# A change to a kernel

A Trainium2 kernel in raw Bass. Each change is traced through the code before it is run; then its result is given, and at the end why.

## The inputs

From the reference program:

~~~python
D_MODEL = 1024
BATCH = 1
SEQ = 256
DEPTH = 2
N_MEM = 256
BRANCH_WIDTH = 512
N_BRANCH = 3
MLA_HEADS = 8
MLA_NOPE = 64
MLA_ROPE = 32
MLA_QK = MLA_NOPE + MLA_ROPE
MLA_V = BRANCH_WIDTH // MLA_HEADS
Q_RANK = 384
KV_RANK = 256
ROPE_THETA = 10000.0
Q_BLOCK = 128
SG_CHUNK = 128
SG_GROUPS = 4
SG_WIDTH = BRANCH_WIDTH
X_HEADS = 4
X_HEAD_DIM = BRANCH_WIDTH // X_HEADS
D_FF = 2688
N_EXPERTS = 8
TOP_K = 2
D_FF_EXPERT = 3584
N_DENSE = (DEPTH + 1) // 2
N_MOE = DEPTH // 2
EPS = 1e-6
P_DQ = Q_RANK
P_DKV = KV_RANK
P_KR = MLA_ROPE
P_SG = 2 * SG_WIDTH
P_XQ = X_HEADS * X_HEAD_DIM
P_GATE = N_BRANCH * D_MODEL
P_TOTAL = P_DQ + P_DKV + P_KR + P_SG + P_XQ + P_GATE
SPLITS = [P_DQ, P_DQ + P_DKV, P_DQ + P_DKV + P_KR, P_DQ + P_DKV + P_KR + P_SG,
          P_DQ + P_DKV + P_KR + P_SG + P_XQ]
kernel_name = 'hybrid_mla_sgmlp_mem_moe_encoder'
~~~

The reference program's inputs, by name, type and shape:

~~~text
x: float32 [1, 256, 1024]
mem: float32 [1, 256, 1024]
positions: int32 [1, 256]
g_mix: float32 [2, 1024]
w_in: float32 [2, 1024, 5280]
g_q: float32 [2, 384]
g_kv: float32 [2, 256]
w_uq: float32 [2, 384, 768]
w_uk: float32 [2, 256, 512]
w_uv: float32 [2, 256, 512]
g_sg: float32 [2, 512]
w_s: float32 [2, 4, 128, 128]
b_s: float32 [2, 4, 128]
g_mem: float32 [1024]
w_mkv: float32 [2, 1024, 1024]
w_br: float32 [2, 3, 512, 1024]
b_gate: float32 [2, 3, 1024]
w_out: float32 [2, 1024, 1024]
g_ffn: float32 [2, 1024]
dense_w1: float32 [1, 1024, 2688]
dense_w3: float32 [1, 1024, 2688]
dense_w2: float32 [1, 2688, 1024]
w_router: float32 [1, 1024, 8]
moe_w1: float32 [1, 8, 1024, 3584]
moe_w3: float32 [1, 8, 1024, 3584]
moe_w2: float32 [1, 8, 3584, 1024]
g_final: float32 [1024]
~~~

## The kernel

This version passes the check below. Parts that the changes do not touch are left out, as marked.

~~~python
from contextlib import ExitStack
import numpy as np
import concourse.bass as bass
from concourse import mybir
F32 = mybir.dt.float32
F32R = mybir.dt.float32r
I32 = mybir.dt.int32
U32 = mybir.dt.uint32
ALU = mybir.AluOpType
ACT = mybir.ActivationFunctionType
AX_X = mybir.AxisListType.X
P = 128
CAP = 128
# ... lines 14 to 19 stand in the diff
EPS = 1e-6
TWO_PI = 6.283185307179586
# ... lines 22 to 24 left out
def plan_psum(depth, heads, x_heads, fcd, nblk):
    groups, used, turn = {}, [0] * 8, [0]
    def take(name, bank=None, among=(0, 1, 2, 3, 6, 7)):
        if bank is None:
            bank = among[turn[0] % len(among)]
# ... lines 30 to 39 stand in the diff
            take(("mv", l, t))
        for n in range(4):
            take(("nT", 3 * l + 1, n))
        for name in ("cq", "ckv", "sv", "su", "qx"):
            for t in range(2):
                take((name, l, t))
# ... lines 46 to 55 stand in the diff
            if step[0] != "O":
                take((step[0], l) + step[1:])
# ... lines 58 to 99 left out
def mixer_steps(heads, x_heads):
    steps = []
    fill = [(n, d) for n in (1, 2) for d in range(8)]
# ... lines 103 to 122 left out
def build(nc, x, mem, positions, g_mix, w_in, g_q, g_kv, w_uq, w_uk, w_uv, g_sg, w_s, b_s, g_mem,
          w_mkv, w_br, b_gate, w_out, g_ffn, dense_w1, dense_w3, dense_w2, w_router, moe_w1, moe_w3,
          moe_w2, g_final, out):
    DEPTH, D, PT = w_in.shape
    SEQ = x.shape[1]
    QR, KVR = g_q.shape[1], g_kv.shape[1]
    SG = g_sg.shape[1]
    G = w_s.shape[1]
    NBR, BW = w_br.shape[1], w_br.shape[2]
    NOPE, ROPE, H, XH = 64, 32, 8, 4
    QK = NOPE + ROPE
    FD, FE, NE = dense_w1.shape[2], moe_w1.shape[3], moe_w1.shape[1]
    T, KD = SEQ // P, D // P
    KB = BW // P
    FCD, FCM = FD // P, FE // P
    BD, BM = 2, 4
    ND, NM = -(-FCD // BD), FCM // BM
# ... lines 140 to 144 left out
    JOBS = NE * (-(-SEQ // CAP))
# ... lines 146 to 148 left out
    with ExitStack() as ctx:
        def sb(name, shape, dt=F32):
            return ctx.enter_context(nc.sbuf_tensor(name, shape, dt))
        def sem(name):
            return ctx.enter_context(nc.semaphore(name))
# ... lines 154 to 160 left out
        hn = sb("hn", [P, T, D])
        hT = [sb(f"hT_{i}", [P, KD, SEQ], F32R) for i in ("hi", "lo")]
        mT = [sb(f"mT_{i}", [P, KD, SEQ], F32R) for i in ("hi", "lo")]
        yT = [sb(f"yT_{i}", [P, 2, KB, SEQ], F32R) for i in ("hi", "lo")]
        cqkv = sb("cqkv", [P, T, QR + KVR + ROPE])
        cT = sb("cT", [P, 5, SEQ])
        sgv = sb("sgv", [P, T * SG])
        qxT = sb("qxT", [P, XH, SEQ])
        mkT = sb("mkT", [P, XH, SEQ])
        mv = sb("mv", [P, T, BW])
        pbuf = sb("pbuf", [P, T * D])
        ident = sb("ident", [P, P])
        lower = sb("lower", [P, P])
# ... lines 174 to 181 stand in the diff
        pos_f = sb("pos_f", [P, T])
        cos_t = sb("cos_t", [P, T, ROPE // 2])
        sin_t = sb("sin_t", [P, T, ROPE // 2])
        sumsq = sb("sumsq", [P, 12])
        rin = sb("rin", [P, 10])
# ... lines 187 to 193 left out
        wrt = sb("wrt", [P, KD, NE])
# ... lines 195 to 209 left out
        v_sb = scratch[:, 3072:3072 + T * BW].rearrange("p (t c) -> p t c", t=T)
# ... lines 211 to 220 left out
        sv = sgv[:, :].rearrange("p (t c) -> p t c", t=T)
        bs_row = hn[:, 0, 0:G * P]
        ws_raw = hn[:, 1, 0:G * P].rearrange("p (g j) -> p g j", g=G)
        wsT = hn[:, 1, G * P:].rearrange("p (g j) -> p g j", g=G)
        sig = cT[:, 0:2, :]
        ang = qxT[:, 0, 0:4 * T * ROPE // 2].rearrange("p (n t r) -> p n t r", n=4, t=T)
# ... lines 227 to 232 stand in the diff
        silu_m = junk.rearrange("p (n s) -> p n s", n=2)
# ... lines 234 to 248 stand in the diff
        ws_in = sem("ws_in")
        row_in = sem("row_in")
        pos_in = sem("pos_in")
        router_in = sem("router_in")
        gf_in = sem("gf_in")
        stored = sem("stored")
        raw_in = [sem(f"raw_in{i}") for i in range(RAW)]
        hi_ready = sem("hi_ready")
        lo_ready = sem("lo_ready")
        pool_step = sem("pool_step")
        consts = sem("consts")
# ... lines 260 to 268 left out
        vn_ready = sem("vn_ready")
# ... lines 270 to 276 left out
        silu_ready = sem("silu_ready")
        gap_ready = sem("gap_ready")
# ... lines 279 to 284 stand in the diff
        y_final = sem("y_final")
        def rows(w, c0, c1, r0=0, r1=None):
            r1 = w.shape[0] if r1 is None else r1
            return w[r0:r1, c0:c1].rearrange("(k p) c -> p k c", p=P)
        pieces, nth_piece = [], {}
        turn = 0
        def piece(key, slots, *parts, split=True, slot=None):
            nonlocal turn
            n_split = sum(1 for p in pieces if p[3] is not None)
            if slot is None:
                slot = turn % slots
                turn += 1
            nth_piece[key] = len(pieces)
            pieces.append((key, slot, parts, n_split if split else None))
        for l in range(DEPTH):
# ... lines 300 to 327 left out
            if l % 2 == 0:
                j = l // 2
                for b in range(ND + 1):
                    if b < ND:
                        z = min((b + 1) * BD * P, FD)
                        for name, w in (("w1", dense_w1), ("w3", dense_w3)):
                            piece((name, l, b), RAW, rows(w[j], b * BD * P, z))
                    if b:
# ... lines 336 to 341 stand in the diff
            if b:
                e_pieces += [("w2", b - 1, 0), ("w2", b - 1, 1)]
        e_pieces += [("w2", NM - 1, 0), ("w2", NM - 1, 1)]
# ... lines 345 to 351 stand in the diff
        def floats(n):
            return sum(src.shape[1] * src.shape[2] for src in pieces[n][2])
# ... lines 354 to 357 left out
        def full(eng, name, j=0):
            reached(eng, name, j)
            return banks[groups[name].bank]
        def read(eng, name, j=0):
            g = groups[name]
            eng.wait_ge(bank_free[g.bank], g.use + g.per * j)
        def free(ins, name):
            ins.then_inc(bank_free[groups[name].bank], 1)
# ... lines 366 to 373 left out
        def room(name, after=0):
            limit = marks[name][0] + after
            for m, n in enumerate(split_order):
                key, slot = pieces[n][:2]
                old = [("piece",) + pieces[split_order[m - SPLIT]][0]] if m >= SPLIT else []
                for q in range(n - 1, -1, -1):
                    if pieces[q][1] == slot:
                        if pieces[q][3] is None:
                            old.append(pieces[q][0])
                        break
                if slot >= MIX_RAW:
                    old.append(("o", key[1], T - 1))
                if any(marks[o][0] >= limit for o in old):
                    return m
# ... lines 388 to 407 stand in the diff
                           allow_small_or_imprecise_dtypes=True).then_inc(consts, 1)
            nc.gpsimd.iota(iota_e[:, :], pattern=[[1, NE]], base=0, channel_multiplier=0,
                           allow_small_or_imprecise_dtypes=True).then_inc(consts, 1)
            nc.gpsimd.memset(rank[:, :, :], -1.0).then_inc(consts, 1)
            nc.gpsimd.memset(comb[:, :, :], 0.0).then_inc(consts, 1)
        N_CONST = 6
        @block.tensor
        def _(pe):
            count, recording = 0, True
            def mark(ins, *names):
                nonlocal count
                count += 1
                ins.then_inc(products, 1)
                if recording:
                    for name in names:
                        marks[name] = [count, 0]
            def claim(name, j=0):
                g = groups[name]
                if g.use > 1:
                    pe.wait_ge(bank_free[g.bank], g.use - 1 + g.per * j)
                return banks[g.bank]
            def acc(bank, lhs, rhs, n):
                for k in range(n):
                    ins = nc.tensor.matmul(bank, lhs(k), rhs(k), start=(k == 0), stop=(k == n - 1))
                return ins
# ... lines 433 to 440 left out
            def weight(key, k):
                n = nth_piece[key]
                m = pieces[n][3]
                pe.wait_ge(lo_ready, m + 1)
                size = floats(n)
                return [w[:, m % SPLIT, 0:size].rearrange("p (k c) -> p k c", k=k) for w in (whi, wlo)]
            def raw_weight(key):
                n = nth_piece[key]
                raw_wait(pe, n)
                return raw[:, pieces[n][1], :]
# ... lines 451 to 459 stand in the diff
                    for t in range(T):
                        a = c * SEQ + t * P
                        ins = nc.tensor.transpose(b[:, a:a + P], src[:, t, tok(2 * n + c)], ident[:, :])
# ... lines 463 to 474 left out
            for l in range(DEPTH):
# ... lines 476 to 492 left out
                def transposed(name, src, norm=None):
                    for n in range(2):
                        w = weight((name, l, n), KD)
                        b = claim((name, l, n))
                        for c in range(2):
                            ins = acc3(b[:, c * SEQ:(c + 1) * SEQ], lambda a, k: w[a][:, k, tok(c)],
                                       lambda a, k: src[a][:, k, :], range(KD), True, True,
                                       None if n or c else norm)
# ... lines 501 to 506 stand in the diff
                token_major("cq", hT, 3 * l + 1)
                token_major("ckv", hT)
                token_major("sv", hT)
# ... lines 510 to 515 left out
                mark(ins, ("wsT", l))
                for t in range(T):
                    read(pe, ("ckv", l, t))
# ... lines 519 to 524 stand in the diff
                    w = raw_weight(("uq", l, n))[:, 0:3 * 384].rearrange("p (k c) -> p k c", k=3)
                    for t in range(T):
                        b = claim(("q", l, t, n))
# ... lines 528 to 530 left out
                for i, name in enumerate(("k", "v")):
                    for t in range(T):
# ... lines 533 to 545 stand in the diff
                    b = claim(name)
                    ins = acc3(b[:, 0:SEQ], lambda a, k: wg[a][:, k, tok(d % 2)], lambda a, k: hT[a][:, k, :],
                               range(KD), True, True)
# ... lines 549 to 561 left out
                for step in steps:
# ... lines 563 to 597 left out
                    elif kind in ("qT", "kT"):
# ... lines 599 to 601 left out
                        src = q_sb if kind == "qT" else k_sb
# ... lines 603 to 635 left out
                for n in range(2):
                    for k in range(2):
                        if n == 0:
                            pe.wait_ge(merged, KD * l + KD // 2 * (k + 1))
# ... lines 640 to 651 left out
                if l % 2 == 0:
                    def up(b_):
                        w1, w3 = weight(("w1", l, b_), KD), weight(("w3", l, b_), KD)
                        last = min(BD, FCD - b_ * BD) - 1
# ... lines 656 to 667 left out
                    def down(b_):
                        m = min(BD, FCD - b_ * BD)
                        w2 = weight(("w2", l, b_), m)
# ... lines 671 to 689 left out
            pe.wait_ge(router_in, 16)
# ... lines 691 to 699 left out
            pe.wait_ge(consts, N_CONST)
# ... lines 701 to 705 left out
            nc.tensor.matmul(b[:, 2 * NE:3 * NE], ones[:, :], mask[:, 0, :], start=True, stop=False)
            ins = nc.tensor.matmul(b[:, 2 * NE:3 * NE], ones[:, :], mask[:, 1, :], start=False, stop=True)
            mark(ins, ("rank", l))
# ... lines 709 to 716 stand in the diff
            def job(j):
                def e_weight(kind, b_, half):
                    i = e_at[kind, b_, half]
                    pe.wait_ge(lo_ready, E0 + i + 1 + PER_E * j)
# ... lines 721 to 735 left out
                def down(b_):
                    read(pe, ("eT", b_), j)
                    for half in range(2):
                        w = e_weight("w2", b_, half)
                        for n in range(2):
                            if b_ == 0 and half == 0:
                                claim(("ey", n), j)
                            last = b_ == NM - 1 and half == 1
# ... lines 744 to 751 left out
                for b_ in range(NM):
# ... lines 753 to 755 left out
                    up("w3", "e3", b_)
# ... lines 757 to 763 stand in the diff
                pe.wait_ge(sel_ready, j + 2)
# ... lines 765 to 768 left out
                read(pe, ("selT", 0), j)
                for n in range(2):
# ... lines 771 to 778 stand in the diff
                job(j)
# ... lines 780 to 788 left out
        def _(sp):
            last_in = {}
            def wait_slot(slot, scratch):
                if slot in last_in:
                    old = pieces[last_in[slot]]
                    if old[3] is None:
                        reached(sp, old[0])
                    else:
# ... lines 797 to 803 stand in the diff
                wait_slot(slot, key[1] if slot >= MIX_RAW and n_split is not None else None)
                offset = 0
                for src in parts:
                    chunks, width = src.shape[1], src.shape[2]
                    dst = raw[:, slot, offset:offset + chunks * width].rearrange("p (k c) -> p k c", k=chunks)
# ... lines 809 to 857 stand in the diff
                nonlocal n_hi
                for m in range(n_hi, m_end):
                    n = split_order[m]
                    raw_wait(act, n)
                    if m >= SPLIT:
                        reached(act, ("piece",) + pieces[split_order[m - SPLIT]][0])
                    nc.scalar.activation(whi[:, m % SPLIT, 0:floats(n)], raw[:, pieces[n][1], 0:floats(n)],
                                         ACT.Copy).then_inc(hi_ready, 1)
                n_hi = max(n_hi, m_end)
# ... lines 867 to 877 left out
            def norm_hi(i, dst, gain):
                for n in range(4):
                    b = full(act, ("nT", i, n))
                    for c in range(2):
                        k = 2 * n + c
                        ins = nc.scalar.activation(dst[0][:, k, :], b[:, c * SEQ:(c + 1) * SEQ], ACT.Copy,
                                                   scale=cols[:, gain + k:gain + k + 1])
                    ins.then_inc(hT_hi, 1)
# ... lines 886 to 898 stand in the diff
                        if l:
# ... lines 900 to 954 left out
                def unit_tanh(n, d):
# ... lines 956 to 962 left out
                    nc.scalar.activation(sig[:, u % 2, :], b[:, 0:SEQ], ACT.Tanh, scale=0.5,
                                         bias=half_gate[:, c:c + 1]).then_inc(tanh_ready, 1)
                own_squares()
                for step in steps:
# ... lines 967 to 987 left out
                    elif kind == "mo":
                        b = full(act, name)
                        nc.scalar.activation(yT[0][:, 1, step[1], :], b[:, 0:SEQ], ACT.Copy).then_inc(y_hi, 1)
# ... lines 991 to 997 left out
                for n in range(2):
                    hi_parts(room(("oT", l, n)))
                    b = full(act, ("oT", l, n))
                    nc.scalar.activation(yT[0][:, 0, 2 * n:2 * n + 2, :].rearrange("p h s -> p (h s)"), b[:, :],
                                         ACT.Copy).then_inc(y_hi, 1)
# ... lines 1003 to 1012 left out
                hi_parts(room(("out", l, 1, 1), 1))
# ... lines 1014 to 1020 stand in the diff
                            norm_hi(3 * l + 3, mT, c_of["mem"])
                        hi_parts(room(("up", l, c)))
# ... lines 1023 to 1028 stand in the diff
            def rows_T(name, n, j):
                b = full(act, name, j)
                for c in range(4):
                    ins = nc.scalar.activation(hselT[0][:, n, c * CAP:(c + 1) * CAP], b[:, c * CAP:(c + 1) * CAP],
                                               ACT.Copy, scale=cols[:, gain + 4 * n + c:gain + 4 * n + c + 1])
                ins.then_inc(rows_hi, 1)
# ... lines 1035 to 1041 stand in the diff
                        act.wait_ge(raw_in[i % RAW], 16 * (PER_E // RAW) * j + (e_base[i % RAW] + 16 * (i // RAW + 1)))
                        reached(act, ("e_piece",) + e_pieces[i - SPLIT], j if i >= SPLIT else j - 1)
                        nc.scalar.activation(whi[:, (E0 + i) % SPLIT, :], raw[:, i % RAW, :],
                                             ACT.Copy).then_inc(hi_ready, 1)
                    n_hi = max(n_hi, i_end)
                def hidden_hi(b_):
                    hi_parts(job_room(("eT", b_)))
                    b = full(act, ("eT", b_), j)
                    nc.scalar.activation(gated_m[0][:, b_ % 2, :], b[:, :], ACT.Copy).then_inc(g_hi, 1)
                for b_ in range(NM):
# ... lines 1052 to 1060 left out
                    else:
                        hi_parts(job_room(("selT", 0)))
# ... lines 1063 to 1075 stand in the diff
            overflow = act.value_load(more[0:1, 0:1], min_val=0, max_val=1)
            with act.If(overflow > 0):
# ... lines 1078 to 1083 left out
        def _(dve):
# ... lines 1085 to 1106 left out
            n_lo = 0
            def lo_parts(m_end):
                nonlocal n_lo
                for m in range(n_lo, m_end):
                    n = split_order[m]
                    size = floats(n)
                    dve.wait_ge(hi_ready, m + 1)
                    V.tensor_tensor(wlo[:, m % SPLIT, 0:size], raw[:, pieces[n][1], 0:size],
                                    whi[:, m % SPLIT, 0:size].bitcast(F32), ALU.subtract).then_inc(lo_ready, 1)
                n_lo = max(n_lo, m_end)
            def normalise(i, t):
                row_scale(i, t)
                V.tensor_scalar(hn[:, t, :], x_sb[:, t, :], rin[:, 6 + t:7 + t], None, ALU.mult).then_inc(hn_ready, 1)
            def normalise_memory():
                for t in range(T):
                    V.tensor_scalar(hn[:, t, :], hn[:, t, :], rin[:, 8 + t:9 + t], None, ALU.mult).then_inc(hn_ready, 1)
            def norm_lo(i, dst, gain):
                for n in range(4):
                    b = full(dve, ("nT", i, n))
                    dve.wait_ge(hT_hi, 4 * i + n + 1)
                    for c in range(2):
                        k = 2 * n + c
                        ins = V.scalar_tensor_tensor(out=dst[1][:, k, :], in0=b[:, c * SEQ:(c + 1) * SEQ],
# ... lines 1130 to 1146 stand in the diff
            for t in range(T):
                link(V.tensor_scalar(ang[:, 0, t, :], inv_freq[:, :], pos_f[:, t:t + 1], None, ALU.mult))
# ... lines 1149 to 1167 left out
            for l in range(DEPTH):
# ... lines 1169 to 1195 left out
                V.tensor_copy(nr[:, 0, 0:4], rin[:, 0:4]).then_inc(lat_inv, 1)
# ... lines 1197 to 1200 left out
                for t in range(T):
                    V.tensor_scalar(sv[:, t, :], sv[:, t, :], rin[:, 4 + t:5 + t], None,
                                    ALU.mult).then_inc(vn_ready, 1)
# ... lines 1204 to 1209 left out
                for n in range(3):
                    lo_parts(room(("cT", l, n)))
                    b = full(dve, ("cT", l, n))
                    for c in range(2 if n < 2 else 1):
                        k = 2 * n + c
# ... lines 1215 to 1224 stand in the diff
                for t in range(T):
                    lo_parts(room(("sg", l, t)))
# ... lines 1227 to 1233 left out
                for t in range(T):
                    read(dve, ("sg", l, t))
                    u = uT[:, :, t * P:(t + 1) * P]
# ... lines 1237 to 1242 stand in the diff
                    for t in range(T):
                        shape = [P, heads, h2]
# ... lines 1245 to 1259 left out
                def unit_merge(n, d):
# ... lines 1261 to 1273 left out
                    if n == 0:
                        link(V.tensor_copy(mT[0][:, d, :], mixT[:, d, :]))
                        V.tensor_tensor(mT[1][:, d, :], mixT[:, d, :], mT[0][:, d, :].bitcast(F32),
                                        ALU.subtract).then_inc(merged, 1)
                for step in steps:
# ... lines 1279 to 1282 left out
                    if kind in ("ms", "as"):
# ... lines 1284 to 1288 left out
                        V.tensor_scalar(nmax[:, nth % 2, :], rmax[:, nth % 2, :], -(XS if kind == "ms" else QS), None,
                                        ALU.mult).then_inc(max_ready, 1)
# ... lines 1291 to 1330 left out
                for n in range(2):
# ... lines 1332 to 1334 left out
                    part = [v[:, 0, 2 * n:2 * n + 2, :].rearrange("p h s -> p (h s)") for v in yT]
# ... lines 1336 to 1349 left out
                lo_parts(room(("out", l, 1, 1), 1))
                norm_lo(3 * l + 2, hT, c_of["ffn"] + l * KD)
# ... lines 1352 to 1358 stand in the diff
                            norm_lo(3 * l + 3, mT, c_of["mem"])
                        lo_parts(room(("up", l, c)))
                        dve.wait_ge(silu_ready, c + 1)
                        b = banks[groups["up", l, c].bank]
                        g = g32_d[:, c % 2, :]
                        part = [v[:, c // BD % 2, c % BD, :] for v in gated_d]
# ... lines 1365 to 1370 stand in the diff
            read(dve, ("logits", l))
            for t in range(T):
# ... lines 1373 to 1375 left out
            V.tensor_tensor(gap[:, 0, :], top_v[:, :, 1], top_v[:, :, 0], ALU.subtract).then_inc(gap_ready, 1)
            dve.wait_ge(consts, N_CONST)
# ... lines 1378 to 1403 left out
            V.tensor_scalar(more[:, :], most[:, 0:1], float(CAP), None, ALU.is_gt).then_inc(flag_ready, 1)
# ... lines 1405 to 1409 left out
            def rows_T(name, n, j, nth):
                b = full(dve, name, j)
                dve.wait_ge(rows_hi, nth)
                for c in range(4):
                    part = [v[:, n, c * CAP:(c + 1) * CAP] for v in hselT]
# ... lines 1415 to 1420 left out
            select(0)
# ... lines 1422 to 1428 stand in the diff
                        s = (E0 + i) % SPLIT
                        dve.wait_ge(hi_ready, PER_E * j + (E0 + i + 1))
                        V.tensor_tensor(wlo[:, s, :], raw[:, i % RAW, :], whi[:, s, :].bitcast(F32),
                                        ALU.subtract).then_inc(lo_ready, 1)
                    n_lo = max(n_lo, i_end)
                def hidden_lo(b_):
                    lo_parts(job_room(("eT", b_)))
                    b = full(dve, ("eT", b_), j)
                    dve.wait_ge(g_hi, NM * j + (b_ + 1))
                    free(V.tensor_tensor(gated_m[1][:, b_ % 2, :], b[:, :], gated_m[0][:, b_ % 2, :].bitcast(F32),
                                         ALU.subtract), ("eT", b_))
                for b_ in range(NM):
# ... lines 1441 to 1447 left out
                    if b_ == 1:
                        full(dve, ("selT", 0), j)
                        V.tensor_copy(cur[:, 0, :], rank[:, :, bass.ds(j + 1, 1)].rearrange("p t o -> p (t o)")).then_inc(cur_ready, 1)
# ... lines 1451 to 1463 stand in the diff
                        read(dve, name, j - 1)
                        b = full(dve, name, j)
# ... lines 1466 to 1471 stand in the diff
            overflow = dve.value_load(more[0:1, 0:1], min_val=0, max_val=1)
# ... lines 1473 to 1476 left out
            for t in range(T):
                row_scale(-1, t)
                V.scalar_tensor_tensor(out=hn[:, t, :], in0=x_sb[:, t, :], scalar=rin[:, 6 + t:7 + t], in1=gf_row,
                                       op0=ALU.mult, op1=ALU.mult).then_inc(y_final, 1)
# ... lines 1481 to 1495 left out
~~~

## The check

Each version is built for the chip and then run in the instruction-level simulator with its race detector on. The run must end, and the outputs must be finite and agree with the reference within bounds. A version can fail by a data race, a semaphore race, a deadlock, NaN or inf, wrong values, a read of memory that it has not written, or a refusal by the build. The simulator fills memory that was never written with NaN and refuses most reads of bytes that still belong to an earlier tile.

## Change 1, to the kernel above

~~~diff
--- before.py
+++ after.py
@@ -14,6 +14,7 @@
 RAW = 7
 MIX_RAW = 3
 SPLIT = 3
+EARLY = 1
 MEM_AT = 6
 SLOT = 2048
 HALF = 512
@@ -30,10 +31,11 @@
             turn[0] += 1
         used[bank] += 1
         groups[name] = Group(bank, used[bank])
+    take("mem_gain")
+    for n in range(4):
+        take(("nT", 0, n))
     take("vecs")
     for l in range(depth):
-        for n in range(4 if l == 0 else 0):
-            take(("nT", 3 * l, n))
         for n in range(2):
             take(("mk", l, n))
         for t in range(2):
@@ -46,10 +48,12 @@
         take(("wsT", l))
         for n in range(3):
             take(("cT", l, n))
+        for t in range(2):
+            take(("sg", l, t))
         for n in range(2):
             for t in range(2):
                 take(("q", l, t, n))
-        for name in ("k", "v", "sg"):
+        for name in ("k", "v"):
             for t in range(2):
                 take((name, l, t))
         for step in mixer_steps(heads, x_heads):
@@ -174,8 +178,8 @@
         ones = sb("ones", [P, P])
         iota_cap = sb("iota_cap", [P, CAP])
         iota_e = sb("iota_e", [P, NE])
-        n_vec = 2 * DEPTH * KD + KD + DEPTH * (3 + 2 + G) + DEPTH * NBR * KD
-        cols = sb("cols", [P, n_vec])
+        n_vec = 2 * DEPTH * KD + DEPTH * (3 + 2 + G) + DEPTH * NBR * KD
+        cols = sb("cols", [P, n_vec + KD])
         half_gate = sb("half_gate", [P, DEPTH * NBR * KD])
         inv_freq = sb("inv_freq", [P, ROPE // 2])
         pos_i = sb("pos_i", [P, T], I32)
@@ -227,6 +231,7 @@
         kr = cT[:, 2, 0:T * ROPE].rearrange("p (t o d) -> p t o d", t=T, o=1)
         gated_tmp = sgv[:, 0:2 * SEQ].rearrange("p (n s) -> p n s", n=2)
         vec_rows = sgv[0:n_vec, 0:P]
+        gain_rows = cqkv[0:KD, 0, 0:P]
         silu_d = junk.rearrange("p (n s) -> p n s", n=4)
         g32_d = pT_flat[:, 0:2 * SEQ].rearrange("p (n s) -> p n s", n=2)
         gated_d = [v[:, :, 0:BD, :] for v in yT]
@@ -234,15 +239,19 @@
         g32_m = pT_flat.rearrange("p (n s) -> p n s", n=2)
         gated_m = [v[:, :, 0:2, :].rearrange("p n a s -> p n (a s)") for v in yT]
         hselT = [v[:, :, 2:4, :].rearrange("p n a s -> p n (a s)") for v in yT]
-        y_sb = qxT[:, :, :].rearrange("p k s -> p (k s)")
-        sel = sgv[:, 0:T * CAP].rearrange("p (t s) -> p t s", t=T)
-        selT = sgv[:, T * CAP:2 * T * CAP].rearrange("p (t s) -> p t s", t=T)
+        hT_flat = [v[:, :, :].rearrange("p k s -> p (k s)") for v in hT]
+        y_part = [v[:, 0:D] for v in hT_flat]
+        sel = hT_flat[0][:, D:D + T * CAP].rearrange("p (t s) -> p t s", t=T)
+        selT = hT_flat[0][:, D + T * CAP:D + 2 * T * CAP].rearrange("p (t s) -> p t s", t=T)
+        hn_part = [v[:, :, :].rearrange("p k s -> p (k s)").rearrange("p (t c) -> p t c", t=T) for v in mT]
         gf_row = mkT[:, :, :].rearrange("p k s -> p (k s)")
         at, c_of = 0, {}
-        for name, n in (("mix", DEPTH * KD), ("ffn", DEPTH * KD), ("mem", KD), ("q", DEPTH * 3),
+        for name, n in (("mix", DEPTH * KD), ("ffn", DEPTH * KD), ("q", DEPTH * 3),
                         ("kv", DEPTH * 2), ("sg", DEPTH * G), ("gate", DEPTH * NBR * KD)):
             c_of[name] = at
             at += n
+        c_of["mem"] = n_vec
+        gain_in = sem("gain_in")
         vecs_in = sem("vecs_in")
         x_in = sem("x_in")
         mem_in = sem("mem_in")
@@ -279,6 +288,9 @@
         gap_exp = sem("gap_exp")
         mask_ready = sem("mask_ready")
         flag_ready = sem("flag_ready")
+        ey_hi = sem("ey_hi")
+        hn_hi = sem("hn_hi")
+        hn_lo = sem("hn_lo")
         y_hi = sem("y_hi")
         cur_ready = sem("cur_ready")
         sel_ready = sem("sel_ready")
@@ -336,6 +348,14 @@
                         piece(("w2", l, b - 1), RAW,
                               rows(dense_w2[j], 0, D, (b - 1) * BD * P, min(b * BD * P, FD)))
         E0 = sum(1 for p in pieces if p[3] is not None)
+        def e_source(kind, b, half, e):
+            if kind == "w2":
+                r0 = (b * BM + half * BM // 2) * P
+                src = moe_w2[0, e, r0:r0 + BM // 2 * P, :]
+            else:
+                src = (moe_w1 if kind == "w1" else moe_w3)[0, e, half * D // 2:(half + 1) * D // 2,
+                                                          b * BM * P:(b + 1) * BM * P]
+            return src.rearrange("(k p) c -> p k c", p=P)
         e_pieces = []
         for b in range(NM):
             e_pieces += [("w1", b, 0), ("w1", b, 1), ("w3", b, 0), ("w3", b, 1)]
@@ -345,7 +365,9 @@
         PER_E = len(e_pieces)
         assert PER_E % RAW == 0 and PER_E % SPLIT == 0
         e_at = {key: i for i, key in enumerate(e_pieces)}
-        e_base = [16 * sum(len(p[2]) for p in pieces if p[1] == s) for s in range(RAW)]
+        for i in range(EARLY):
+            piece(("e", i), RAW, e_source(*e_pieces[i], 0))
+        e_base = [16 * sum(len(p[2]) for p in pieces if p[1] == s and p[0][0] != "e") for s in range(RAW)]
         def raw_wait(eng, n):
             s = pieces[n][1]
             eng.wait_ge(raw_in[s], 16 * sum(len(p[2]) for p in pieces[:n + 1] if p[1] == s))
@@ -388,20 +410,30 @@
             return len(split_order)
         def job_room(name, after=0):
             limit = marks[name][0] + after
-            return sum(1 for i in range(PER_E)
+            return sum(1 for i in range(PER_E + EARLY)
                        if i < SPLIT or marks[("e_piece",) + e_pieces[i - SPLIT]][0] < limit)
         block = ctx.enter_context(nc.Block())
         @block.gpsimd
         def _(pool):
-            n = 0
-            for tile, value in ((ident, 0.0), (lower, 1.0), (ones, 1.0)):
-                nc.gpsimd.memset(tile[:, :], value).then_inc(pool_step, 1)
+            nc.gpsimd.memset(ident[:, :], 0.0).then_inc(pool_step, 1)
+            pool.wait_ge(pool_step, 1)
+            nc.gpsimd.affine_select(out=ident[:, :], in_=ident[:, :], compare_op=ALU.not_equal, fill=1.0,
+                                    base=0, pattern=[[-1, P]], channel_multiplier=1).then_inc(consts, 1)
+            for name, v in (("mix", g_mix), ("ffn", g_ffn), ("q", g_q), ("kv", g_kv), ("sg", g_sg)):
+                n = v.shape[0] * v.shape[1] // P
+                pool.dma_start(vec_rows[c_of[name]:c_of[name] + n, :],
+                               v.rearrange("l (k p) -> (l k) p", p=P)).then_inc(vecs_in, 16)
+            pool.dma_start(vec_rows[c_of["gate"]:n_vec, :],
+                           b_gate.rearrange("l n (k p) -> (l n k) p", p=P)).then_inc(vecs_in, 16)
+            pool.dma_start(pos_i[:, :], positions[0].rearrange("(t p) -> p t", p=P),
+                           allow_slow_non_contiguous=True).then_inc(pos_in, 16)
+            pool.dma_start(wrt[:, :, :], w_router[0].rearrange("(k p) e -> p k e", p=P)).then_inc(router_in, 16)
+            for tile in (lower, ones):
+                nc.gpsimd.memset(tile[:, :], 1.0).then_inc(pool_step, 1)
             for i in range(ROPE // 2):
                 f = np.float32(1.0) / np.power(np.float32(10000.0), np.float32(2 * i) / np.float32(ROPE))
                 nc.gpsimd.memset(inv_freq[:, i:i + 1], float(f)).then_inc(pool_step, 1)
             pool.wait_ge(pool_step, 3)
-            nc.gpsimd.affine_select(out=ident[:, :], in_=ident[:, :], compare_op=ALU.not_equal, fill=1.0,
-                                    base=0, pattern=[[-1, P]], channel_multiplier=1).then_inc(consts, 1)
             nc.gpsimd.affine_select(out=lower[:, :], in_=lower[:, :], compare_op=ALU.is_gt, fill=0.0,
                                     base=0, pattern=[[1, P]], channel_multiplier=-1).then_inc(consts, 1)
             nc.gpsimd.iota(iota_cap[:, :], pattern=[[1, CAP]], base=0, channel_multiplier=0,
@@ -451,9 +483,9 @@
             def tok(t):
                 return slice(t * P, (t + 1) * P)
             pe.wait_ge(consts, 1)
-            pe.wait_ge(vecs_in, 16 * 7)
-            b = claim("vecs")
-            mark(nc.tensor.transpose(b[:, 0:n_vec], vec_rows, ident[0:n_vec, 0:n_vec]), "vecs")
+            pe.wait_ge(gain_in, 16)
+            b = claim("mem_gain")
+            mark(nc.tensor.transpose(b[:, 0:KD], gain_rows, ident[0:KD, 0:KD]), "mem_gain")
             def transpose_rows(name, src, n):
                 b = claim(name)
                 for c in range(min(2, src.shape[2] // P - 2 * n)):
@@ -501,6 +533,9 @@
                         mark(ins, (name, l, n), ("piece", name, l, n))
                 if l == 0:
                     transpose_norm(0)
+                    pe.wait_ge(vecs_in, 16 * 6)
+                    b = claim("vecs")
+                    mark(nc.tensor.transpose(b[:, 0:n_vec], vec_rows, ident[0:n_vec, 0:n_vec]), "vecs")
                 transposed("mk", mT, 3 * l)
                 token_major("mv", mT)
                 transpose_norm(3 * l + 1)
@@ -519,6 +554,13 @@
                     read(pe, ("cq", l, t))
                 for n in range(3):
                     transpose_rows(("cT", l, n), cqkv[:, :, 0:QR + KVR], n)
+                pe.wait_ge(vn_ready, T * (l + 1))
+                read(pe, ("wsT", l))
+                for t in range(T):
+                    b = claim(("sg", l, t))
+                    for g in range(G):
+                        ins = nc.tensor.matmul(b[:, tok(g)], sv[:, t, tok(g)], wsT[:, g, :], start=True, stop=True)
+                    mark(ins, ("sg", l, t))
                 for n in range(3):
                     read(pe, ("cT", l, n))
                 for n in range(2):
@@ -533,13 +575,6 @@
                         b = claim((name, l, t))
                         ins = acc(b[:, :], lambda k: cT[:, 3 + k, tok(t)], lambda k: w[:, 2 * i + k, :], 2)
                         mark(ins, (name, l, t), *([("ukv", l)] if i and t else []))
-                pe.wait_ge(vn_ready, T * (l + 1))
-                read(pe, ("wsT", l))
-                for t in range(T):
-                    b = claim(("sg", l, t))
-                    for g in range(G):
-                        ins = nc.tensor.matmul(b[:, tok(g)], sv[:, t, tok(g)], wsT[:, g, :], start=True, stop=True)
-                    mark(ins, ("sg", l, t))
                 def unit(n, d):
                     name = ("unit", l, n, d)
                     wg = weight(("gate", l, n, d // 2), KD)
@@ -709,8 +744,12 @@
             def gather(name, n, j):
                 b = claim(name, j)
                 for c in range(4):
-                    ins = acc(b[:, c * CAP:(c + 1) * CAP], lambda t: hn[:, t, tok(4 * n + c)], lambda t: sel[:, t, :], T)
+                    for t in range(T):
+                        for a in range(2):
+                            ins = nc.tensor.matmul(b[:, c * CAP:(c + 1) * CAP], hn_part[a][:, t, tok(4 * n + c)],
+                                                   sel[:, t, :], start=(t + a == 0), stop=(t + a == T))
                 mark(ins, name)
+            pe.wait_ge(hn_lo, T)
             pe.wait_ge(sel_ready, 1)
             for n in range(2):
                 gather(("gather0", l, n), n, 0)
@@ -757,7 +796,7 @@
                     if b_ == 0:
                         b = claim(("selT", 0), j)
                         for t in range(T):
-                            ins = nc.tensor.transpose(b[:, tok(t)], sel[:, t, :], ident[:, :])
+                            ins = nc.tensor.transpose(b[:, tok(t)], sel[:, t, :].bitcast(F32), ident[:, :])
                         mark(ins, ("selT", 0))
                     if b_:
                         down(b_ - 1)
@@ -771,8 +810,9 @@
                     read(pe, ("ey", n), j)
                     for t in range(T):
                         b = claim(("scatter", 2 * n + t), j)
-                        ins = nc.tensor.matmul(b[:, :], selT[:, t, :], y_sb[:, n * HALF:(n + 1) * HALF],
-                                               start=True, stop=True)
+                        for a in range(2):
+                            ins = nc.tensor.matmul(b[:, :], selT[:, t, :], y_part[a][:, n * HALF:(n + 1) * HALF],
+                                                   start=(a == 0), stop=(a == 1))
                         mark(ins, ("scatter", 2 * n + t))
             before, names = count, set(marks)
             with pe.Fori(0, NE) as j:
@@ -797,7 +837,8 @@
                         sp.wait_ge(lo_ready, old[3] + 1)
                 if scratch is not None:
                     read(sp, ("o", scratch, T - 1))
-            sp.dma_start(hn[:, :, :], mem[0].rearrange("(t p) c -> p t c", p=P)).then_inc(mem_in, 16)
+            for t in range(T):
+                sp.dma_start(hn[:, t, :], mem[0, t * P:(t + 1) * P, :]).then_inc(mem_in, 16)
             for n, (key, slot, parts, n_split) in enumerate(pieces):
                 if n == MIX_RAW:
                     sp.dma_start(x_sb[:, :, :], x[0].rearrange("(t p) c -> p t c", p=P)).then_inc(x_in, 16)
@@ -809,49 +850,31 @@
                     sp.dma_start(dst, src).then_inc(raw_in[slot], 16)
                     offset += chunks * width
                 last_in[slot] = n
-            def job_loads(j, e, first_job):
-                for i, (kind, b, half) in enumerate(e_pieces):
+            def job_loads(j, e, e_next):
+                for i in range(EARLY, PER_E + EARLY):
                     slot = i % RAW
-                    if first_job and i < RAW:
-                        wait_slot(slot, DEPTH - 1 if slot >= MIX_RAW else None)
-                    else:
-                        sp.wait_ge(lo_ready, E0 + i - RAW + 1 + PER_E * j)
-                    if kind == "w2":
-                        r0 = (b * BM + half * BM // 2) * P
-                        src = moe_w2[0, e, r0:r0 + BM // 2 * P, :]
-                    else:
-                        src = (moe_w1 if kind == "w1" else moe_w3)[0, e, half * D // 2:(half + 1) * D // 2,
-                                                                  b * BM * P:(b + 1) * BM * P]
-                    src = src.rearrange("(k p) c -> p k c", p=P)
+                    sp.wait_ge(lo_ready, E0 + i - RAW + 1 + PER_E * j)
+                    src = e_source(*e_pieces[i % PER_E], e if i < PER_E else e_next)
                     dst = raw[:, slot, :].rearrange("p (k c) -> p k c", k=src.shape[1])
                     sp.dma_start(dst, src).then_inc(raw_in[slot], 16)
-            job_loads(0, 0, True)
-            with sp.Fori(1, NE) as e:
-                job_loads(e, e, False)
+            with sp.Fori(0, NE - 1) as e:
+                job_loads(e, e, e + 1)
+            job_loads(NE - 1, NE - 1, 0)
             read(sp, ("nT", 3 * DEPTH - 1, 3))
             sp.dma_start(gf_row, g_final.partition_broadcast(P)).then_inc(gf_in, 16)
             sp.wait_ge(flag_ready, 1)
             overflow = sp.value_load(more[0:1, 0:1], min_val=0, max_val=1)
             with sp.If(overflow > 0):
-                with sp.Fori(0, JOBS - NE) as e:
-                    job_loads(e + NE, e, False)
+                with sp.Fori(0, NE - 1) as e:
+                    job_loads(e + NE, e, e + 1)
+                job_loads(JOBS - 1, NE - 1, 0)
             for t in range(T):
                 sp.wait_ge(y_final, t + 1)
                 sp.dma_start(out[0, t * P:(t + 1) * P, :], hn[:, t, :]).then_inc(stored, 16)
             sp.wait_ge(stored, 16 * T)
         @block.scalar
         def _(act):
-            act.dma_start(vec_rows[c_of["mem"]:c_of["mem"] + KD, :],
-                          g_mem.rearrange("(k p) -> k p", p=P)).then_inc(vecs_in, 16)
-            for name, v in (("mix", g_mix), ("ffn", g_ffn), ("q", g_q), ("kv", g_kv), ("sg", g_sg)):
-                n = v.shape[0] * v.shape[1] // P
-                act.dma_start(vec_rows[c_of[name]:c_of[name] + n, :],
-                              v.rearrange("l (k p) -> (l k) p", p=P)).then_inc(vecs_in, 16)
-            act.dma_start(vec_rows[c_of["gate"]:n_vec, :],
-                          b_gate.rearrange("l n (k p) -> (l n k) p", p=P)).then_inc(vecs_in, 16)
-            act.dma_start(pos_i[:, :], positions[0].rearrange("(t p) -> p t", p=P),
-                          allow_slow_non_contiguous=True).then_inc(pos_in, 16)
-            act.dma_start(wrt[:, :, :], w_router[0].rearrange("(k p) e -> p k e", p=P)).then_inc(router_in, 16)
+            act.dma_start(gain_rows, g_mem.rearrange("(k p) -> k p", p=P)).then_inc(gain_in, 16)
             n_sq = 0
             n_hi = 0
             def hi_parts(m_end):
@@ -886,13 +909,14 @@
             n_unit = 0
             for l in range(DEPTH):
                 if l == 0:
-                    act.wait_ge(mem_in, 16)
                     for t in range(T):
+                        act.wait_ge(mem_in, 16 * (t + 1))
                         square(hn[:, t, :], D, 10 + t)
-                    read(act, "vecs")
+                    read(act, "mem_gain")
                     hi_parts(2)
                     norm_hi(0, mT, c_of["mem"])
                     hi_parts(SPLIT)
+                    read(act, "vecs")
                     act.wait_ge(x_in, 16)
                 for n in range(2):
                     for t in range(T):
@@ -1014,7 +1038,8 @@
                 norm_hi(3 * l + 2, hT, c_of["ffn"] + l * KD)
                 own_squares()
                 if l % 2 == 0:
-                    act.dma_start(hn[:, :, :], mem[0].rearrange("(t p) c -> p t c", p=P)).then_inc(mem_in, 16)
+                    for t in range(T):
+                        act.dma_start(hn[:, t, :], mem[0, t * P:(t + 1) * P, :]).then_inc(mem_in, 16)
                     for c in range(FCD):
                         if c == MEM_AT:
                             hi_parts(room(("nT", 3 * l + 3, 0)))
@@ -1023,6 +1048,8 @@
                         b = full(act, ("up", l, c))
                         nc.scalar.activation(silu_d[:, c % 4, :], b[:, 0:SEQ], ACT.Silu).then_inc(silu_ready, 1)
                     hi_parts(room(("y", l, 3), 1))
+            for t in range(T):
+                nc.scalar.activation(hn_part[0][:, t, :], hn[:, t, :], ACT.Copy).then_inc(hn_hi, 1)
             act.wait_ge(gap_ready, 1)
             nc.scalar.activation(gap[:, 1, :], gap[:, 0, :], ACT.Exp).then_inc(gap_exp, 1)
             gain = c_of["ffn"] + (DEPTH - 1) * KD
@@ -1035,7 +1062,7 @@
             for n in range(2):
                 rows_T(("gather0", DEPTH - 1, n), n, 0)
             def expert(j):
-                n_hi = 0
+                n_hi = EARLY
                 def hi_parts(i_end):
                     nonlocal n_hi
                     for i in range(n_hi, i_end):
@@ -1063,13 +1090,14 @@
                         b = full(act, ("selT", 0), j)
                         free(nc.scalar.activation(selT.rearrange("p t s -> p (t s)"), b[:, 0:T * P],
                                                   ACT.Copy), ("selT", 0))
-                for n in range(2):
-                    hi_parts(job_room(("gather", n)))
+                hidden_hi(NM - 1)
+                for n in range(2):
                     rows_T(("gather", n), n, j)
-                hidden_hi(NM - 1)
-                hi_parts(PER_E)
-                b = full(act, ("ey", 0), j)
-                free(nc.scalar.activation(y_sb[:, 0:HALF], b[:, :], ACT.Copy), ("ey", 0))
+                hi_parts(job_room(("ey", 0)))
+                for n in range(2):
+                    b = full(act, ("ey", n), j)
+                    nc.scalar.activation(y_part[0][:, n * HALF:(n + 1) * HALF], b[:, :], ACT.Copy).then_inc(ey_hi, 1)
+                hi_parts(PER_E + EARLY)
             with act.Fori(0, NE) as j:
                 expert(j)
             act.wait_ge(flag_ready, 1)
@@ -1130,17 +1158,20 @@
                                                      scalar=cols[:, gain + k:gain + k + 1],
                                                      in1=dst[0][:, k, :].bitcast(F32), op0=ALU.mult, op1=ALU.subtract)
                     free(ins, ("nT", i, n))
-            b = full(dve, "vecs")
-            V.tensor_copy(cols[:, :], b[:, 0:n_vec])
-            free(V.tensor_scalar(half_gate[:, :], b[:, c_of["gate"]:n_vec], 0.5, None, ALU.mult), "vecs")
-            read(dve, "vecs")
+            b = full(dve, "mem_gain")
+            free(V.tensor_copy(cols[:, n_vec:], b[:, 0:KD]), "mem_gain")
+            read(dve, "mem_gain")
             dve.wait_ge(squares, N_SQ[0])
             means(8, 10, sumsq[:, 10:12], D)
             inv_sqrt(8, 10)
             normalise_memory()
             lo_parts(2)
             norm_lo(0, mT, c_of["mem"])
+            b = full(dve, "vecs")
+            V.tensor_copy(cols[:, 0:n_vec], b[:, 0:n_vec])
+            free(V.tensor_scalar(half_gate[:, :], b[:, c_of["gate"]:n_vec], 0.5, None, ALU.mult), "vecs")
             lo_parts(SPLIT)
+            read(dve, "vecs")
             dve.wait_ge(pos_in, 16)
             dve.wait_ge(pool_step, 3 + ROPE // 2)
             link(V.tensor_copy(pos_f[:, :], pos_i[:, :]))
@@ -1215,10 +1246,6 @@
                         g = c_of["q"] + l * 3 + k if k < 3 else c_of["kv"] + l * 2 + k - 3
                         ins = V.tensor_scalar(cT[:, k, :], b[:, c * SEQ:(c + 1) * SEQ], cols[:, g:g + 1], None, ALU.mult)
                     free(ins, ("cT", l, n))
-                for t in range(T):
-                    lo_parts(room(("v", l, t)))
-                    b = full(dve, ("v", l, t))
-                    free(V.tensor_scalar(v_sb[:, t, :], b[:, :], rin[:, 2 + t:3 + t], None, ALU.mult), ("v", l, t))
                 dve.wait_ge(row_in, 16 * (l + 1))
                 for n in range(2):
                     read(dve, ("su", l, n))
@@ -1237,6 +1264,10 @@
                     link(V.tensor_tensor(u, u, mixed[:, t, :].rearrange("p (g i) -> p g i", g=G), ALU.mult))
                 link(V.tensor_copy(yT[0][:, 0, :, :], uT))
                 V.tensor_tensor(yT[1][:, 0, :, :], uT, yT[0][:, 0, :, :].bitcast(F32), ALU.subtract).then_inc(yb_ready, 1)
+                for t in range(T):
+                    lo_parts(room(("v", l, t)))
+                    b = full(dve, ("v", l, t))
+                    free(V.tensor_scalar(v_sb[:, t, :], b[:, :], rin[:, 2 + t:3 + t], None, ALU.mult), ("v", l, t))
                 def rotate(dst, src, heads, ready):
                     h2 = ROPE // 2
                     tmp = sgv[:, :].rearrange("p (n t h r) -> p n t h r", n=4, t=T, h=H)[:, :, :, 0:heads, :]
@@ -1352,7 +1383,7 @@
                 if l % 2 == 0:
                     for c in range(FCD):
                         if c == MEM_AT - 2:
-                            dve.wait_ge(mem_in, 32)
+                            dve.wait_ge(mem_in, 16 * 2 * T)
                             normalise_memory()
                         if c == MEM_AT:
                             lo_parts(room(("nT", 3 * l + 3, 0)))
@@ -1365,6 +1396,10 @@
                         link(V.tensor_tensor(g, silu_d[:, c % 4, :], b[:, SEQ:2 * SEQ], ALU.mult))
                         link(V.tensor_copy(part[0], g))
                         free(V.tensor_tensor(part[1], g, part[0].bitcast(F32), ALU.subtract), ("up", l, c))
+            for t in range(T):
+                dve.wait_ge(hn_hi, t + 1)
+                V.tensor_tensor(hn_part[1][:, t, :], hn[:, t, :], hn_part[0][:, t, :].bitcast(F32),
+                                ALU.subtract).then_inc(hn_lo, 1)
             l = DEPTH - 1
             b = full(dve, ("logits", l))
             free(V.tensor_copy(logits[:, :, :].rearrange("p t e -> p (t e)"), b[:, 0:T * NE]), ("logits", l))
@@ -1422,7 +1457,7 @@
             for n in range(2):
                 rows_T(("gather0", l, n), n, 0, n + 1)
             def expert(j):
-                n_lo = 0
+                n_lo = EARLY
                 def lo_parts(i_end):
                     nonlocal n_lo
                     for i in range(n_lo, i_end):
@@ -1451,13 +1486,16 @@
                         V.tensor_copy(cur[:, 1, :], comb[:, :, bass.ds(j, 1)].rearrange("p t o -> p (t o)")).then_inc(cur_ready, 1)
                         dve.wait_ge(cur_ready, 2 * j + 3)
                         select(j + 1)
-                for n in range(2):
-                    lo_parts(job_room(("gather", n)))
+                hidden_lo(NM - 1)
+                for n in range(2):
                     rows_T(("gather", n), n, j, 2 * j + (n + 3))
-                hidden_lo(NM - 1)
-                lo_parts(PER_E)
-                b = full(dve, ("ey", 1), j)
-                free(V.tensor_copy(y_sb[:, HALF:D], b[:, :]), ("ey", 1))
+                lo_parts(job_room(("ey", 0)))
+                for n in range(2):
+                    b = full(dve, ("ey", n), j)
+                    dve.wait_ge(ey_hi, 2 * j + (n + 1))
+                    part = [v[:, n * HALF:(n + 1) * HALF] for v in y_part]
+                    free(V.tensor_tensor(part[1], b[:, :], part[0].bitcast(F32), ALU.subtract), ("ey", n))
+                lo_parts(job_room(("scatter", 0)))
                 for n in range(2):
                     for t in range(T):
                         name = ("scatter", 2 * n + t)
@@ -1466,6 +1504,7 @@
                         xs = x_sb[:, t, n * HALF:(n + 1) * HALF]
                         free(V.scalar_tensor_tensor(out=xs, in0=b[:, :], scalar=cur[:, 1, t:t + 1], in1=xs,
                                                     op0=ALU.mult, op1=ALU.add), name)
+                lo_parts(PER_E + EARLY)
             with dve.Fori(0, NE) as j:
                 expert(j)
             dve.wait_ge(flag_ready, 1)
~~~

### Trace

1. The diff, in order:
   - `EARLY = 1`.
   - `plan_psum`: takes `mem_gain`, then `nT 0`, then `vecs`; moves `sg` before `q`.
   - `cols`: mem gain moves to its end. New `gain_rows` in `cqkv`.
   - Views: `y_part`, `sel`, `selT` in `hT`, `hn_part` in `mT`.
   - Semaphores `gain_in`, `ey_hi`, `hn_hi`, `hn_lo`.
   - `e_source`, one early expert piece, `e_base`, `job_room`.
   - Pool: ident first, then the vector, position and router DMAs moved from ACT.
   - PE: `mem_gain` first, `vecs` after `transpose_norm(0)`, `sg` earlier, split gather and scatter.
   - SP: `mem` as two DMAs, `job_loads` shifted by one piece.
   - ACT: per-tile `mem_in` waits, `hn_hi`, reordered expert tail.
   - DVE: matching changes, `v` evacuation after `sg`.

2. Vector columns. The counts are mix 16, ffn 16, q 6, kv 4, sg 8, gate 48, so `n_vec` is 98. The gate starts at 50 and `b[:, 50:98]` is 48 wide, which equals `half_gate`. `c_of["mem"] = 98` and `cols` is 106 wide. `vecs_in` gets five DMAs plus the gate, six in all, and PE waits `16 * 6`. The total matches.

3. Are `cols` bytes written before use? DVE copies `cols[:, n_vec:]` and frees `mem_gain`; ACT does `read(act, "mem_gain")` before `norm_hi(0, ...)`. Columns 0 to 97 come after `norm_lo(0)`, and both engines read `vecs` before anything else uses them. `gain_rows` is first overwritten by the later `cq` evacuation, whose `full` follows the `mem_gain` transpose in PE's product count. Closed.

4. PSUM order. The plan gives `mem_gain` bank 0, `nT` banks 1, 2, 3, 6, `vecs` bank 7, `mk` banks 0 and 1. PE issues in that order. `mk 0` waits one free of bank 0, given by the `mem_gain` copy. No reordering mismatch.

5. Pool. `wait_ge(pool_step, 1)` comes when only the ident memset has been issued. Later memsets bring 2 and 3, then 16 more. The wait at 3 keeps its old form. `consts` gets ident first, so PE's wait of 1 means ident; the total stays 6.

6. `sg` moved. PE waits `vn_ready` and `wsT` before `q`, and DVE now handles `sg` before `v`. Six takes back from `sg 0` and `sg 1` stand the two `qx` banks; `k 0` and `k 1` then reuse the `sg` banks, freed by DVE work that asks for no `k` or `v`. Could DVE block on `v` first? It cannot, since its `v` loop now stands after. The `wsT` evacuation itself is in left-out lines.

7. The memory load. SP now issues, with nothing between, `for t in range(T): sp.dma_start(hn[:, t, :], ...).then_inc(mem_in, 16)`. T is 2, so two DMAs add to one semaphore. ACT runs `act.wait_ge(mem_in, 16 * (t + 1))` and then `square(hn[:, t, :], D, 10 + t)`.
   - First trip: the wait is for 16 and the read is of `hn[:, 0, :]`.
   - Last trip: the wait is for 32, which needs both DMAs in full.

   Is 16 reached only by DMA 0? Each DMA covers 128 partitions and runs on 16 engines, each posting +1. If engine 3 is slow on DMA 0 while engine 5 has finished both, the count can reach 16 with engine 3's share of tile 0 missing. The Trainium skill's DMA page states exactly this: two in-flight DMAs sharing one semaphore can let the first threshold pass early, and it asks for one semaphore per in-flight slot. The same SP queue does not order completion across engines.

8. Does any other line order DMA 1 after DMA 0's completion? SP has no wait between the two `dma_start` calls. ACT has only its own `gain_rows` DMA before the wait, and that concerns `gain_in`. The old line was one DMA and one wait of 16, so its count could only mean that DMA. The suspicion stays: the wait at 16 can be met by increments of either DMA.

9. The second load of `hn`, from ACT, also makes two DMAs, but DVE waits `16 * 2 * T` = 64, which is all four. That one closes. `gain_in` has one DMA; `vecs_in` is awaited at its whole total.

10. Early expert piece. `pieces` gets `("e", 0)` after `E0` is counted, and `e_base` leaves it out, so its increment is the 16 in `e_base + 16 * (i // RAW + 1)` for i = 0. Later code takes it as slot 0; the value of `turn` depends on lines left out. PER_E is 42: 7 blocks with four up pieces and two `w2`. At i = 42 the slot is 0 and the target is `96 * j + e_base + 112`, equal to that of i = 0 at j + 1. SP waits `lo_ready >= E0 + 36 + 42j`, the previous user of slot 0. For i = 1 to 6 in the first job the old `wait_slot` is replaced by `lo_ready`; whether the previous occupants match depends on the left-out piece list.

11. Expert tail. ACT's `job_room(("ey", 0))` admits i = 42, because piece 39, `("w2", NM-2, 1)`, is marked before `ey`. PE needs pieces up to 41 for `ey`, and both ACT and DVE convert them first. At the last job, `job_loads(NE - 1, NE - 1, 0)` supplies piece 42, so no conversion starves. The overflow branch starts at i = 1 with that piece already present.

12. New views. `hT` has 2048 columns: y 0 to 1023, sel 1024 to 1279, selT 1280 to 1535, disjoint. `selT` and `y_part[0]` are written by ACT, `y_part[1]` by DVE after `ey_hi`, and PE reads after `ey` is freed. A next-job write of `y_part` follows `full` of that job's `ey`, and one of `selT` follows `full` of that job's `selT`, both later on PE than the previous scatter. `hn_part` in `mT` is written after layer 1's `nT`, which follows the `out` matmuls on PE; `hn_lo` orders the gather. Gather flags start at t = a = 0 and stop at t = a = 1, summing to 2. PE's F32 transpose of `sel` uses a bitcast. These close.

13. Forecast. The wait of 16 on `mem_in` with two DMAs in flight is present on every run, at the very start, and no printed line orders it. It is a semaphore whose threshold different increments can satisfy; the stale read of `hn[:, 0, :]` would be its consequence. The unseen slot alignment of the early piece is the lesser risk. If the detector treats one queue's DMAs as completing in order, the version would probably pass. The likelier report is a semaphore race.

Verdict before the run: it fails with a semaphore race (chance of passing: 30 in 100).

### Result

The version failed with a semaphore race.

~~~text
SemaphoreRace: Activation (I-8039) waits for semaphore $112 mem_in >= 16, which can be met by SP (I-7030) (incremented it to 16) and also by SP (I-7031) (incremented it to 32): on hardware the wait may pass after either.
~~~

## Trying a fix

Step 7 found it. Activation I-8039 is the t = 0 wait on mem_in >= 16; SP I-7030 and I-7031 are the two tile loads. Each tile needs its own semaphore; the later reload must then count on both.

~~~diff
--- before.py
+++ after.py
@@ -255,5 +255,5 @@
         vecs_in = sem("vecs_in")
         x_in = sem("x_in")
-        mem_in = sem("mem_in")
+        mem_in = [sem(f"mem_in{t}") for t in range(T)]
         ws_in = sem("ws_in")
         row_in = sem("row_in")
@@ -839,5 +839,5 @@
                     read(sp, ("o", scratch, T - 1))
             for t in range(T):
-                sp.dma_start(hn[:, t, :], mem[0, t * P:(t + 1) * P, :]).then_inc(mem_in, 16)
+                sp.dma_start(hn[:, t, :], mem[0, t * P:(t + 1) * P, :]).then_inc(mem_in[t], 16)
             for n, (key, slot, parts, n_split) in enumerate(pieces):
                 if n == MIX_RAW:
@@ -911,5 +911,5 @@
                 if l == 0:
                     for t in range(T):
-                        act.wait_ge(mem_in, 16 * (t + 1))
+                        act.wait_ge(mem_in[t], 16)
                         square(hn[:, t, :], D, 10 + t)
                     read(act, "mem_gain")
@@ -1040,5 +1040,5 @@
                 if l % 2 == 0:
                     for t in range(T):
-                        act.dma_start(hn[:, t, :], mem[0, t * P:(t + 1) * P, :]).then_inc(mem_in, 16)
+                        act.dma_start(hn[:, t, :], mem[0, t * P:(t + 1) * P, :]).then_inc(mem_in[t], 16)
                     for c in range(FCD):
                         if c == MEM_AT:
@@ -1384,5 +1384,6 @@
                     for c in range(FCD):
                         if c == MEM_AT - 2:
-                            dve.wait_ge(mem_in, 16 * 2 * T)
+                            for t in range(T):
+                                dve.wait_ge(mem_in[t], 32)
                             normalise_memory()
                         if c == MEM_AT:
~~~

Each wait of 16 can now be met only by its own tile's first load, since the reload is issued by ACT after that wait. DVE's 32 counts both loads of each tile. One semaphore is added, and a left-out use of mem_in would break the build, which is unlikely. The larger risk is a fault that the early stop hid, above all the early expert piece's slot, which rests on left-out lines. Chance of passing: 77 in 100.

The patched version passed the check.

The run confirms that one semaphore per tile closes the reported race; the patched version was not run on a chip. The patch cures the fault and keeps both split loads, so ACT can still square tile 0 while tile 1 is in flight. It gives up no part of the change and costs one more semaphore. DVE's two waits for 32 ask for the same four loads as the old 64. The forecast's risk of a hidden fault did not show.

## Why change 1 failed

The rule is the message's, and the Trainium skill's DMA page states the mechanism: with two DMAs in flight on one semaphore, the second's early engine completions can fill the first threshold. Before the change, one DMA brought both tiles and ACT waited once for its full count, so no other increment could meet that wait.

A run on a chip could go wrong: in the trip t = 0, `square(hn[:, t, :], D, 10 + t)` could read partitions not yet landed. The page reports such stale reads on trn2; this kernel was not run there.

The trace in hindsight. The forecast was right. Step 7 decided it, by asking whether 16 could be reached without all of DMA 0, and step 8 found no line ordering the two loads. Step 13's doubt, that the detector might treat "one queue's DMAs as completing in order", is settled: it does not. Steps 6 and 10 said that they rested on left-out lines (the `wsT` evacuation, the value of `turn`); step 3's claim about the `cq` evacuation also rests on one. The patched version leaves those parts of the change as they were and passed, so the check found no fault in them, though the printed lines still do not show why.

To carry over. When one DMA is split into several that are in flight together on one semaphore, check each wait below the full total: it is safe only where each increment that it does not count is ordered after the wait, or after the increments that it counts. Otherwise give each load its own semaphore, or wait for the full total of the loads in flight; a semaphore per tile is the cure that keeps a separate wait for each tile here.
